# A change to a kernel

A Trainium2 kernel in Tile for eight cores. Each change is traced through the code before it is run; then its result is given, and at the end why.

## The inputs

From the reference program:

~~~python
D_MODEL = 2048
BATCH = 1
SEQ = 256
DEPTH = 2
HEAD_DIM = 64
BLOCK = 128
GROUP_WIDTH = D_MODEL // 4
MIX_WIDTH = 4 * GROUP_WIDTH
ROPE_THETA = 10000.0
NEG_INF = -1e30
LN_EPS = 1e-5
RMS_EPS = 1e-5
A_HEADS = GROUP_WIDTH // HEAD_DIM
A_KV_HEADS = 2
SWA_WINDOW = 128
B_HEADS = GROUP_WIDTH // (2 * HEAD_DIM)
B_VDIM = 2 * HEAD_DIM
C_HEADS = GROUP_WIDTH // HEAD_DIM
DILATION_PAIRS = ((128, 1), (512, 4), (2048, 16))
D_HEADS = GROUP_WIDTH // HEAD_DIM
IDX_HEADS = 8
IDX_DIM = 64
DSA_TOPK_MAX = 256
PEER_HEADS = 8
PEER_TOPK = 16
N_KEYS = 128
N_EXPERTS = N_KEYS * N_KEYS
PEER_QDIM = 256
PEER_HALF = PEER_QDIM // 2
PEER_BLOCK = 128
ALPHA = (2 * DEPTH) ** 0.25
BETA = (8 * DEPTH) ** -0.25
VALUE_SLOTS = (2, 5, 8, 11)
IN_WIDTH = sum(IN_SPLITS)
kernel_name = 'hybrid_headgroup_swa_diff_dilated_dsa_peer_deepnorm'
_drawn_inputs = setup_float32
def setup_float32(seed: int = 0) -> dict:
    key = jax.random.key(0)
    ks = jax.random.split(key, 14)
    f = jnp.float32
    offsets = np.concatenate([[0], np.cumsum(IN_SPLITS)])
    col_scale = np.ones((IN_WIDTH,), np.float32)
    for slot in VALUE_SLOTS:
        col_scale[offsets[slot]:offsets[slot + 1]] = BETA
    x = jax.random.normal(ks[0], (BATCH, SEQ, D_MODEL), f)
    w_in = jax.random.normal(ks[1], (DEPTH, D_MODEL, IN_WIDTH), f) * (D_MODEL ** -0.5) * jnp.asarray(col_scale)
    attn_sinks = 0.5 * jax.random.normal(ks[2], (DEPTH, A_HEADS), f)
    diff_lambda = 0.1 * jax.random.normal(ks[3], (DEPTH, 4, HEAD_DIM), f)
    diff_norm_g = 1.0 + 0.02 * jax.random.normal(ks[4], (DEPTH, B_VDIM), f)
    w_out = jax.random.normal(ks[5], (DEPTH, MIX_WIDTH, D_MODEL), f) * (MIX_WIDTH ** -0.5) * BETA
    ln1_g = 1.0 + 0.02 * jax.random.normal(ks[6], (DEPTH, D_MODEL), f)
    ln1_b = 0.02 * jax.random.normal(ks[7], (DEPTH, D_MODEL), f)
    peer_wq = jax.random.normal(ks[8], (DEPTH, D_MODEL, PEER_HEADS * PEER_QDIM), f) * (D_MODEL ** -0.5)
    peer_keys = jax.random.normal(ks[9], (DEPTH, PEER_HEADS, 2, N_KEYS, PEER_HALF), f) * (PEER_HALF ** -0.5)
    peer_u = jax.random.normal(ks[10], (DEPTH, N_EXPERTS, D_MODEL), f) * (D_MODEL ** -0.5)
    peer_v = jax.random.normal(ks[11], (DEPTH, N_EXPERTS, D_MODEL), f) * BETA * (PEER_HEADS ** -0.5)
    ln2_g = 1.0 + 0.02 * jax.random.normal(ks[12], (DEPTH, D_MODEL), f)
    ln2_b = 0.02 * jax.random.normal(ks[13], (DEPTH, D_MODEL), f)
    return {'x': x, 'w_in': w_in, 'attn_sinks': attn_sinks, 'diff_lambda': diff_lambda,
            'diff_norm_g': diff_norm_g, 'w_out': w_out, 'ln1_g': ln1_g, 'ln1_b': ln1_b,
            'peer_wq': peer_wq, 'peer_keys': peer_keys, 'peer_u': peer_u, 'peer_v': peer_v,
            'ln2_g': ln2_g, 'ln2_b': ln2_b}
def setup_float32(seed=0):
    import zlib
    import numpy as np
    out = dict(_drawn_inputs(seed))
    spreads = {}
    factors = {'attn_sinks': 8.0, 'diff_lambda': 5.29, 'diff_norm_g': 7.636}
    for name, (base, spread) in spreads.items():
        noise = np.random.default_rng([zlib.crc32(name.encode()), seed]).standard_normal(out[name].shape)
        drawn = base * np.exp(spread * noise) if base else spread * noise
        out[name] = __import__('jax').numpy.asarray(drawn.astype(out[name].dtype))
    for name, factor in factors.items():
        out[name] = (out[name] * factor).astype(out[name].dtype)
    return out
def setup_inputs():
    return {k: jnp.asarray(v).astype(jnp.bfloat16) for k, v in setup_float32(0).items()}
~~~

## The kernel

This version passes the check below. Parts that the changes do not touch are left out, as marked.

~~~python
import math
import ml_dtypes
import numpy as np
import concourse.bass as bass
from concourse import mybir
BF = mybir.dt.bfloat16
F32 = mybir.dt.float32
U32 = mybir.dt.uint32
AL = mybir.AluOpType
AF = mybir.ActivationFunctionType
AX = mybir.AxisListType
E = mybir.EngineType
GROUPS = [list(range(8))]
DEPTH = 2
ALPHA = (2 * DEPTH) ** 0.25
EPS = 1e-5
NEG = -1e30
MARK = -3e38
SCALE = 0.125
OFF = dict(aq=0, ak=512, av=640, bq=768, bk=1280, bv=1792, cq=2304, ck=2816, cv=3328,
           dq=3840, dk=4352, dv=4416, iq=4480, ik=4992, iw=5056)
TC = 16
def input_shard_spec():
    a = ("core_a", "core_b", "hbm")
    return {
        "peer_u": (None, a, None),
        "peer_v": (None, a, None),
        "peer_wq": (None, None, a),
        "peer_keys": (None, a, None, None, None),
    }
def _tables():
# ... lines 32 to 35 left out
    cos4, sin4 = np.tile(cos, (4, 1)), np.tile(sin, (4, 1))
# ... lines 37 to 45 left out
    d0, d1 = q - k0, q + 128 - k1
# ... lines 47 to 51 left out
    ident = np.eye(128)
    iota = np.tile(np.arange(128)[None, :], (128, 1))
    iota16 = np.tile(np.arange(16)[None, :], (128, 1))
# ... lines 55 to 57 left out
    at, parts, pos = {}, [], 0
    for k, v in cols.items():
        at[k] = (pos, pos + v.shape[1])
# ... lines 61 to 63 left out
def kernel(tc, ins, outs):
    nc = tc.nc
    pid = nc.sync.partition_id()
    at, table = _tables()
# ... lines 68 to 70 left out
    SYNC = mybir.DependencyInfo(mybir.DependencyClass.Sync, mybir.DependencyReason.DATA)
    from contextlib import ExitStack
    with ExitStack() as st:
        st.enter_context(tc.manual_schedule(engines={E.PE, E.Activation, E.DVE, E.Pool, E.SP}))
        cst = st.enter_context(tc.sbuf_pool(name="cst", bufs=1))
        wts = st.enter_context(tc.sbuf_pool(name="wts", bufs=1))
        ln = st.enter_context(tc.sbuf_pool(name="ln", bufs=1))
        ps = st.enter_context(tc.psum_pool(name="ps", bufs=1))
        def pst(name, tag, bufs, dt=F32):
            return ps.tile([128, 512 if dt == F32 else 1024], dt, name=name, tag=tag, bufs=bufs)
        def mm(name, dt=F32):
            return pst(name, "mm", 4, dt)
        def pa(name, dt=F32):
            return pst(name, "pa", 2, dt)
        def pb(name, dt=F32):
            return pst(name, "pb", 2, dt)
        ctab = cst.tile([128, table.shape[1]], BF, name="ctab_s")
        def C(k):
            return ctab[:, at[k][0]:at[k][1]]
        ident = C("ident")
        n0 = at["iota"][0]
        xt = [cst.tile([128, 8, 8, 32], BF, name=f"xt{h}") for h in range(2)]
        xrow = [wts.tile([128, 2048], BF, name=f"xrow{b}", tag="un", bufs=2) for b in range(2)]
        xown = wts.tile([32, 2048], BF, name="xown", tag="at")
        nc.scalar.dma_start(out=ctab[:, :n0], in_=cdram[:, :n0])
        for b in range(2):
            nc.sync.dma_start(out=xrow[b][:], in_=x[0, b * 128:(b + 1) * 128, :])
        nc.sync.dma_start(out=xown[:], in_=x[0, bass.ds(pid * 32, 32), :])
        chain = []
        def big(dst, src, depth=3):
            i = nc.sync.dma_start(out=dst, in_=src)
            if len(chain) >= depth:
                tc.add_manual_dep(i.ins, chain[-depth].ins.name, SYNC, reason="bounded prefetch")
            chain.append(i)
        base = cst.tile([128, 1], F32, name="base")
        eps = cst.tile([128, 1], F32, name="eps")
        nc.vector.memset(eps[:], EPS)
        lnrow = cst.tile([128, 128], BF, name="lnrow")
        lnp = cst.tile([128, DEPTH, 4, 16], BF, name="lnp")
        sinks = cst.tile([128, DEPTH, 1], BF, name="sinks")
        lamr = cst.tile([128, DEPTH, 256], BF, name="lamr")
        sgrow = cst.tile([DEPTH, 64], BF, name="sgrow")
        def xk(m):
            return xt[m // 8][:, :, m % 8, :]
        def load_params():
            for l in range(DEPTH):
                for i, k in enumerate(("ln1_g", "ln1_b", "ln2_g", "ln2_b")):
                    r = (l * 4 + i) * 16
                    nc.scalar.dma_start(out=lnrow[r:r + 16, :], in_=ins[k][l].rearrange("(m p) -> m p", p=128))
                nc.gpsimd.dma_start(out=lamr[:, l, :], in_=ins["diff_lambda"][l].rearrange("a b -> (a b)").unsqueeze(0).to_broadcast([128, 256]))
                nc.sync.dma_start(out=sinks[:, l, :],
                                  in_=ins["attn_sinks"][l, bass.ds(pid, 1)].unsqueeze(0).to_broadcast([128, 1]))
                nc.sync.dma_start(out=sgrow[l:l + 1, :], in_=ins["diff_norm_g"][l, bass.ds((pid % 2) * 64, 64)].unsqueeze(0))
            nc.sync.dma_start(out=base[:], in_=bdram[bass.ds(pid, 1), :].rearrange("a p -> p a"))
        def load_win(l, defer=None):
            w = {k: wts.tile([128, 16, n], BF, name=f"w{k}", tag=f"w{k}")
                 for k, n in (("2", 128), ("3", 200), ("0", 128), ("1", 128), ("v", 256), ("4", 128), ("5", 128))}
            def ld(k, c, o, n):
                src = w_in[l, :, o:o + n] if isinstance(o, int) else w_in[l, :, bass.ds(o, n)]
                def go():
                    big(w[k][:, :, c:c + n], src.rearrange("(m p) c -> p m c", p=128))
                if defer is None:
                    go()
                else:
                    defer.append(go)
            g, h, own = pid // 4, pid // 2, pid * 64
            ld("2", 0, OFF["dq"] + own, 64)
            ld("2", 64, OFF["iq"] + own, 64)
            ld("3", 0, OFF["dk"], 64)
            ld("3", 64, OFF["ik"], 72)
            ld("3", 136, OFF["dv"], 64)
            ld("4", 0, OFF["bq"] + h * 128, 128)
            ld("5", 0, OFF["bk"] + h * 128, 128)
            ld("v", 128, OFF["bv"] + own, 64)
            ld("v", 192, OFF["bv"] + h * 128 + 64 - (pid % 2) * 64, 64)
            ld("0", 0, OFF["aq"] + own, 64)
            ld("0", 64, OFF["cq"] + own, 64)
            ld("1", 0, OFF["ak"] + g * 64, 64)
            ld("1", 64, OFF["ck"] + own, 64)
            ld("v", 0, OFF["av"] + g * 64, 64)
            ld("v", 64, OFF["cv"] + own, 64)
            return w
        def load_wout(l):
            wo = wts.tile([128, 2, 2048], BF, name="wo", tag="wo")
            for j, hf, o in ((0, 0, 0), (0, 64, 1024), (1, 0, 512), (1, 64, 1536)):
                big(wo[hf:hf + 64, j, :], w_out[l, bass.ds(pid * 64 + o, 64), :])
            return wo
        def load_wq(l):
            wq = wts.tile([128, 16, 256], BF, name="wq", tag="wo")
            big(wq[:], ins["peer_wq"][l].rearrange("(m p) c -> p m c", p=128))
            return wq
        def load_un(l, j):
            un = wts.tile([128, 2, 2048], BF, name="un", tag="un", bufs=2)
            for a in range(2):
                i = 2 * j + a
                big(un[:, a, :], ins["peer_u"][l, i * 128:(i + 1) * 128, :])
            return un
        def load_v(l, s):
            v = wts.tile([128, 16, 256], BF, name="v", tag="slab", bufs=8)
            for a in range(2):
                big(v[:, 8 * a:8 * a + 8, :], ins["peer_v"][l, a * 1024:(a + 1) * 1024, s * 256:(s + 1) * 256].rearrange("(i p) d -> p i d", p=128))
            return v
        def all_gather(dst, src, pattern="R p f -> S p R f"):
            with tc.collective(replica_groups=GROUPS, shared_outs=[dst], sems=1) as cc:
                (recv,) = cc.sems
                inc = cc.remote_dma_broadcast_einops(dst, src, remote_sem=recv, repeat=pattern)
                cc.wait_inc(recv, inc, acquire=[dst])
        def exchange(dsts, srcs, **how):
            with tc.collective(replica_groups=GROUPS, shared_outs=dsts, sems=len(dsts)) as cc:
                sems = list(cc.sems)
                incs = [cc.remote_dma_broadcast_einops(d, a, remote_sem=r, **how) for d, a, r in zip(dsts, srcs, sems)]
                for d, r, n in zip(dsts, sems, incs):
                    cc.wait_inc(r, n, acquire=[d])
        def all_to_all(snd):
            rcv = [wts.tile([128, 8, 256], BF, name=f"rcv{h}", tag=f"rcv{h}") for h in range(2)]
            exchange([r[:] for r in rcv], [a[:].rearrange("p s m t -> p s (m t)") for a in snd], rearrange="R p S f -> S p R f")
            return rcv
        def send_tiles():
            return [wts.tile([128, 8, 8, 32], BF, name=f"snd{h}", tag=f"snd{h}") for h in range(2)]
# ... lines 190 to 192 left out
        xres = cst.tile([128, 16, 32], F32, name="xres")
# ... lines 194 to 209 left out
        ninv = cst.tile([128, 128], BF, name="ninv")
        nc.vector.tensor_scalar(out=ninv[:], in0=C("ones"), scalar1=1.0 / 2048, scalar2=None, op0=AL.mult)
        vinv = cst.tile([128, 128], BF, name="vinv")
        nc.vector.tensor_scalar(out=vinv[:], in0=C("ones"), scalar1=1.0 / 128, scalar2=None, op0=AL.mult)
        neglam = cst.tile([128, DEPTH], F32, name="neglam")
        sgain = cst.tile([64, DEPTH], F32, name="sgain")
        sinkf = cst.tile([128, DEPTH], F32, name="sinkf")
        nsink = cst.tile([128, DEPTH], F32, name="nsink")
        kts = [cst.tile([128, 2, 128], BF, name=f"kt{l}") for l in range(DEPTH)]
        def derive_params():
            pt = mm("pt", BF)
            nc.tensor.transpose(pt[:, 0:128], lnrow[:], ident)
            nc.tensor.transpose(pt[0:64, 128:128 + DEPTH], sgrow[:], ident[0:DEPTH, 0:DEPTH])
            nc.vector.tensor_copy(out=lnp[:].rearrange("p a b c -> p (a b c)"), in_=pt[:, 0:128])
            for l in range(DEPTH):
                lam_init = 0.8 - 0.6 * math.exp(-0.3 * l)
                pr = ln.tile([128, 2, 64], F32, name="pr")
                lv = lamr[:, l, :].rearrange("p (a b c) -> p a b c", a=2, b=2)
                nc.vector.tensor_tensor(out=pr[:], in0=lv[:, :, 0, :], in1=lv[:, :, 1, :], op=AL.mult)
                sm = ln.tile([128, 2], F32, name="sm")
                nc.vector.tensor_reduce(out=sm[:], in_=pr[:], axis=AX.X, op=AL.add)
                nc.scalar.activation(out=sm[:], in_=sm[:], func=AF.Exp)
                nc.vector.tensor_tensor(out=neglam[:, l:l + 1], in0=sm[:, 1:2], in1=sm[:, 0:1], op=AL.subtract)
                nc.vector.tensor_scalar(out=neglam[:, l:l + 1], in0=neglam[:, l:l + 1], scalar1=-lam_init, scalar2=None, op0=AL.add)
                nc.vector.tensor_scalar(out=sgain[:, l:l + 1], in0=pt[0:64, 128 + l:129 + l], scalar1=1.0 - lam_init, scalar2=None, op0=AL.mult)
                nc.vector.tensor_copy(out=sinkf[:, l:l + 1], in_=sinks[:, l, :])
                nc.vector.tensor_scalar(out=nsink[:, l:l + 1], in0=sinks[:, l, :], scalar1=-1.0, scalar2=None, op0=AL.mult)
        knt = wts.tile([128, DEPTH, 2, 128], BF, name="knt", tag="rcv0")
        kns = [knt[:, l] for l in range(DEPTH)]
        def late_loads():
            nc.scalar.dma_start(out=ctab[:, n0:], in_=cdram[:, n0:])
            for l in range(DEPTH):
                nc.scalar.dma_start(out=kns[l], in_=ins["peer_keys"][l, 0].rearrange("s n c -> n s c"))
        def late_consts():
            for l in range(DEPTH):
                kn = kns[l]
                pt = mm("pt", BF)
                for s in range(2):
                    nc.tensor.transpose(pt[:, s * 128:(s + 1) * 128], kn[:, s, :], ident)
                nc.vector.tensor_copy(out=kts[l][:].rearrange("p s n -> p (s n)"), in_=pt[:, 0:256])
        blks = [(0, 0, 128), (1, 128, 256)]
        def rr(*gens):
            live = list(gens)
            while live:
                for g in list(live):
                    try:
                        next(g)
                    except StopIteration:
                        live.remove(g)
        fills = []
        pre = {}
        def ut_slab(l, j, out, dve=True):
            un = pre.pop((l, j), None)
            if un is None:
                un = load_un(l, j)
            ut = wts.tile([128, 16, 256], BF, name="ut", tag="slab", bufs=8)
            for mq in range(4):
                pt = pa("ptu", BF) if mq % 2 else mm("ptu", BF)
                for k in range(4):
                    m = mq * 4 + k
                    for a in range(2):
                        nc.tensor.transpose(pt[:, k * 256 + a * 128:k * 256 + a * 128 + 128], un[:, a, m * 128:(m + 1) * 128], ident)
                dst = ut[:, mq * 4:mq * 4 + 4, :].rearrange("p m e -> p (m e)")
                if dve and mq % 2:
                    nc.vector.tensor_copy(out=dst, in_=pt[:])
                else:
                    nc.scalar.copy(out=dst, in_=pt[:])
            out.append(ut)
            if (l, j + 2) not in pre and j + 2 < 8:
                pre[(l, j + 2)] = load_un(l, j + 2)
        def fill(n, dve=True):
            while n and fills:
                fills.pop(0)(dve)
                n -= 1
        def queue_ut(l):
            out = []
            for j in range(2):
                if (l, j) not in pre:
                    pre[(l, j)] = load_un(l, j)
            for j in range(8):
                fills.append(lambda dve, j=j: ut_slab(l, j, out, dve))
            return out
        def add_ln(rcv, l, which, last=False):
            z = [ln.tile([128, 8, 32], F32, name=f"z{h}") for h in range(2)]
            zz = [ln.tile([128, 8, 64], BF, name=f"zz{h}") for h in range(2)]
            zp = [mm(f"zp{h}") for h in range(2)]
            stp = mm("stp")
            ms = [slice(0, 8), slice(8, 16)]
            for h in range(2):
                for r in range(8):
                    nc.tensor.matmul(zp[h][:, 0:256], lhsT=ident, rhs=rcv[h][:, r, :], start=(r == 0), stop=(r == 7))
                nc.vector.scalar_tensor_tensor(out=z[h][:].rearrange("p m t -> p (m t)"), in0=xres[:, ms[h], :].rearrange("p m t -> p (m t)"),
                                               scalar=ALPHA, in1=zp[h][:, 0:256], op0=AL.mult, op1=AL.add)
                nc.scalar.activation(out=zz[h][:, :, 32:64], in_=z[h][:], func=AF.Square)
                nc.vector.tensor_copy(out=zz[h][:, :, 0:32], in_=z[h][:])
            for m in range(16):
                nc.tensor.matmul(stp[:, 0:64], lhsT=ninv[:], rhs=zz[m // 8][:, m % 8, :], start=(m == 0), stop=(m == 15))
            sv = ln.tile([128, 3, 32], F32, name="sv")
            nc.vector.tensor_copy(out=sv[:, 0:2, :].rearrange("p a t -> p (a t)"), in_=stp[:, 0:64])
            nc.vector.tensor_tensor(out=sv[:, 2, :], in0=sv[:, 0, :], in1=sv[:, 0, :], op=AL.mult)
            nc.vector.tensor_tensor(out=sv[:, 2, :], in0=sv[:, 1, :], in1=sv[:, 2, :], op=AL.subtract)
            nc.scalar.activation(out=sv[:, 2, :], in_=sv[:, 2, :], func=AF.Ln, bias=eps[:])
            nc.scalar.activation(out=sv[:, 2, :], in_=sv[:, 2, :], func=AF.Exp, scale=-0.5)
            def bt(a):
                return a.unsqueeze(1).to_broadcast([128, 8, 32])
            def bm(i, h):
                return lnp[:, l, 2 * which + i, ms[h]].unsqueeze(2).to_broadcast([128, 8, 32])
            xo = [ln.tile([128, 8, 32], BF, name=f"xo{h}", bufs=2) for h in range(2)]
            for h in range(2):
                nc.vector.tensor_tensor(out=z[h][:], in0=z[h][:], in1=bt(sv[:, 0, :]), op=AL.subtract)
                nc.vector.tensor_tensor(out=z[h][:], in0=z[h][:], in1=bm(0, h), op=AL.mult)
            for h in range(2):
                nc.vector.tensor_tensor(out=z[h][:], in0=z[h][:], in1=bt(sv[:, 2, :]), op=AL.mult)
                nc.vector.tensor_tensor(out=xo[h][:], in0=z[h][:], in1=bm(1, h), op=AL.add)
            if not last:
                exchange([a[:].rearrange("p r m t -> p r (m t)") for a in xt], [a[:].rearrange("p m t -> p (m t)") for a in xo],
                         repeat="R p f -> S p R f")
                for h in range(2):
                    nc.vector.tensor_tensor(out=xres[:, ms[h], :], in0=z[h][:], in1=bm(1, h), op=AL.add)
            return xo
        def attention(l, w, wo, wk):
            rp = {}
            def proj(i, ptile):
                wt = w[str(i)]
                pp = ptile("pp")
                for m in range(16):
                    nc.tensor.matmul(pp[:, 0:256], lhsT=wt[:, m, 0:128], rhs=xk(m), start=(m == 0), stop=(m == 15))
                    if m % 4 == 3:
                        yield
                qb = wk.tile([128, 256], BF, name="qb")
                nc.scalar.copy(out=qb[:], in_=pp[:, 0:256])
                yield
                nc.tensor.matmul(pp[:, 256:512], lhsT=C("rot"), rhs=qb[:], start=True, stop=True)
                t1 = wk.tile([128, 256], BF, name="t1")
                nc.vector.tensor_tensor(out=t1[:], in0=qb[:], in1=C("cos"), op=AL.mult)
                yield
                t2 = wk.tile([128, 256], BF, name="t2")
                nc.vector.tensor_tensor(out=t2[:], in0=pp[:, 256:512], in1=C("sin"), op=AL.mult)
                r = wk.tile([128, 256], BF, name=f"rp{i}", bufs=1)
                nc.vector.tensor_tensor(out=r[:], in0=t1[:], in1=t2[:], op=AL.add)
                rp[i] = r
            def end(g):
                for _ in g:
                    pass
            xtc = wts.tile([128, 16, 8, 32], BF, name="xtc", tag="at")
            for h in range(2):
                nc.vector.tensor_copy(out=xtc[:, 8 * h:8 * h + 8], in_=xt[h][:].rearrange("p r m t -> p m r t"))
            def xc(m, b):
                return xtc[:, m, 4 * b:4 * b + 4, :].rearrange("p r t -> p (r t)")
            def step(g, n):
                for _ in range(n):
                    next(g, None)
# ... lines 362 to 365 left out
            iqa = wts.tile([128, 8, 256], BF, name="iqa", tag="iqa")
            all_gather(iqa[:], rp[2][:])
            step(g3, 3)
            vd = wk.tile([128, 2, 64], BF, name="vd", bufs=1)
            iw = wk.tile([128, 2, 8], F32, name="iw", bufs=1)
# ... lines 371 to 378 left out
            dg = [wts.tile([128, 8, 128], BF, name=f"dg{b}", tag=f"snd{b}") for b in range(2)]
            for h in range(8):
                nc.vector.tensor_scalar(out=dg[1][:, h, :], in0=ident, scalar1=iw[:, 1, h:h + 1], scalar2=None, op0=AL.mult)
            step(g4, 5)
            for h in range(8):
                nc.scalar.activation(out=dg[0][:, h, :], in_=ident, func=AF.Copy, scale=iw[:, 0, h:h + 1])
            vs = wk.tile([128, 2, 256], BF, name="vs", bufs=1)
            def vproj(c0):
                pv = mm("pvs")
                for b in range(2):
                    for m in range(16):
                        nc.tensor.matmul(pv[:, b * 128:(b + 1) * 128], lhsT=xc(m, b), rhs=w["v"][:, m, c0:c0 + 128], start=(m == 0), stop=(m == 15))
                        if m % 8 == 7:
                            yield
                nc.scalar.copy(out=vs[:, :, c0:c0 + 128], in_=pv[:, 0:256].rearrange("p (b c) -> p b c", b=2))
            nsel = wk.tile([128, 384], BF, name="nsel", bufs=1)
            scp = {}
            def index_scores(b, c0, nk):
                sc = scp[b] = mm("scp")
                per = 512 // nk
                n = 8 // per
                rps, rls = {}, {}
                def front(i):
                    rps[i] = pb("rps")
                    for j in range(per):
                        nc.tensor.matmul(rps[i][:, j * nk:(j + 1) * nk], lhsT=iqa[64:128, per * i + j, b * 128:(b + 1) * 128], rhs=rp[3][64:128, 0:nk], start=True, stop=True)
                    rls[i] = wk.tile([128, 512], BF, name="rl", bufs=3)
                    if i % 2 and b:
                        nc.vector.tensor_scalar(out=rls[i][:], in0=rps[i][:], scalar1=0.0, scalar2=None, op0=AL.max)
                    else:
                        nc.scalar.activation(out=rls[i][:], in_=rps[i][:], func=AF.Relu)
                front(0)
                nc.tensor.matmul(sc[:, 0:nk], lhsT=ident, rhs=C("causal")[:, c0:c0 + nk], start=True, stop=False)
                front(1)
                for i in range(n):
                    yield
                    for j in range(per):
                        h = per * i + j
                        nc.tensor.matmul(sc[:, 0:nk], lhsT=dg[b][:, h, :], rhs=rls[i][:, j * nk:(j + 1) * nk], start=False, stop=(h == 7))
                    if i + 2 < n:
                        front(i + 2)
            def top64(b, c0, nk):
                wrk = wk.tile([128, 256], F32, name="wrk")
                src = scp[b]
                for r in range(8):
                    m8 = wk.tile([128, 8], F32, name="m8")
                    nc.vector.max(out=m8[:], in_=src[:, 0:nk])
                    nc.vector.match_replace(out=wrk[:, 0:nk], in_to_replace=m8[:], in_values=src[:, 0:nk], imm_value=MARK)
                    src = wrk
                    yield
                nc.vector.tensor_scalar(out=nsel[:, c0:c0 + nk], in0=wrk[:, 0:nk], scalar1=-2e38, scalar2=NEG, op0=AL.is_gt, op1=AL.mult)
            mt = [wk.tile([128, 256], BF, name=f"mt{i}", bufs=1) for i in range(2)]
            def softmax(tg, qt, kt, r0, mask, out, extra=None, cnt=None, sink=False, sub=blks):
# ... lines 432 to 438 left out
                mx = wk.tile([128, 2], F32, name="mx" + tg, bufs=1)
                for b, c0, nk in sub:
                    nc.vector.tensor_reduce(out=mx[:, b:b + 1], in_=sp[:, c0:c0 + nk], axis=AX.X, op=AL.max)
                ng = wk.tile([128, 2], F32, name="ng" + tg, bufs=1)
# ... lines 443 to 448 left out
                p = wk.tile([128, 384], BF, name="p" + tg, bufs=1)
                sm = wk.tile([128, 2], F32, name="smx" + tg, bufs=1)
# ... lines 451 to 453 left out
                if sink:
                    es = wk.tile([128, 2], F32, name="es", bufs=1)
                    nc.scalar.activation(out=es[:], in_=ng[:], func=AF.Exp, bias=sinkf[:, l:l + 1])
                yield
                if cnt is not None:
                    p2 = wk.tile([128, 384], BF, name="pc" + tg, bufs=1)
# ... lines 460 to 465 left out
                rc = wk.tile([128, 2], F32, name="rc" + tg, bufs=1)
                nc.vector.reciprocal(out=rc[:, bs], in_=sm[:, bs])
                out.extend((p, rc))
            def norm(p, rc, sub=blks):
                for b, c0, nk in sub:
                    nc.vector.tensor_scalar(out=p[:, c0:c0 + nk], in0=p[:, c0:c0 + nk], scalar1=rc[:, b:b + 1], scalar2=None, op0=AL.mult)
            def ptrans(p, tg, js=(0, 1, 2)):
                pt = pa("ptp", BF)
                for j in js:
                    nc.tensor.transpose(pt[:, j * 128:(j + 1) * 128], p[:, j * 128:(j + 1) * 128], ident)
                t = wk.tile([128, 384], BF, name="pts" + tg, bufs=1)
                sl = slice(js[0] * 128, js[-1] * 128 + 128)
                nc.scalar.copy(out=t[:, sl], in_=pt[:, sl])
                return t
            def av(op, r0, nr, t, vv, v0, bb=(0, 1)):
                if 0 in bb:
                    nc.tensor.matmul(op[r0:r0 + nr, 0:128], lhsT=vv[:, 0, v0:v0 + nr], rhs=t[:, 0:128], start=True, stop=True)
                if 1 in bb:
                    nc.tensor.matmul(op[r0:r0 + nr, 128:256], lhsT=vv[:, 0, v0:v0 + nr], rhs=t[:, 128:256], start=True, stop=False)
                    nc.tensor.matmul(op[r0:r0 + nr, 128:256], lhsT=vv[:, 1, v0:v0 + nr], rhs=t[:, 256:384], start=False, stop=True)
            def chain_d(b):
                out = []
                yield from softmax(f"d{b}", rp[2], rp[3], 0, C("causal"), out, extra=nsel, sub=blks[b:b + 1])
                p, rc = out
                norm(p, rc, blks[b:b + 1])
                yield
                t = ptrans(p, f"d{b}", (0,) if b == 0 else (1, 2))
                yield
                op = pb("opd")
                av(op, 64, 64, t, vd, 0, (b,))
                yield
                cs = slice(b * 128, (b + 1) * 128)
                nc.scalar.copy(out=mt[1][64:128, cs], in_=op[64:128, cs])
            def chain_ac(tg, r0, **kw):
                out = []
                yield from softmax(tg, rp[0], rp[1], r0, C("swa") if r0 == 0 else C("dil"), out, **kw)
                p, rc = out
                norm(p, rc)
                yield
                t = ptrans(p, tg)
                yield
                op = pb("op" + tg)
                av(op, r0, 64, t, vs, r0)
                yield
                nc.scalar.copy(out=mt[0][r0:r0 + 64, :], in_=op[r0:r0 + 64, 0:256])
            def chain_b():
                o1, o2 = [], []
                s1 = softmax("b1", rp[4], rp[5], 0, C("causal"), o1)
                s2 = softmax("b2", rp[4], rp[5], 64, C("causal"), o2)
                for _ in range(3):
                    next(s1, None)
                    next(s2, None)
                    yield
                (p1, r1), (p2, r2) = o1, o2
                nc.vector.tensor_scalar(out=r2[:], in0=r2[:], scalar1=neglam[:, l:l + 1], scalar2=None, op0=AL.mult)
                norm(p1, r1)
                pd = wk.tile([128, 384], BF, name="pd", bufs=1)
                for b, c0, nk in blks:
                    nc.vector.scalar_tensor_tensor(out=pd[:, c0:c0 + nk], in0=p2[:, c0:c0 + nk], scalar=r2[:, b:b + 1], in1=p1[:, c0:c0 + nk],
                                                   op0=AL.mult, op1=AL.add)
                yield
                t = ptrans(pd, "b")
                yield
                op = pb("opb")
                av(op, 0, 128, t, vs, 128)
                sq = wk.tile([128, 256], BF, name="sq", bufs=1)
                nc.scalar.activation(out=sq[:], in_=op[:, 0:256], func=AF.Square)
                yield
                nc.tensor.matmul(op[:, 256:512], lhsT=vinv[:], rhs=sq[:], start=True, stop=True)
                rs = wk.tile([64, 256], F32, name="rs", bufs=1)
                nc.scalar.activation(out=rs[:], in_=op[0:64, 256:512], func=AF.Ln, bias=eps[0:64, :])
                nc.scalar.activation(out=rs[:], in_=rs[:], func=AF.Exp, scale=-0.5)
                yield
                nc.vector.scalar_tensor_tensor(out=mt[1][0:64, :], in0=op[0:64, 0:256], scalar=sgain[:, l:l + 1], in1=rs[:], op0=AL.mult, op1=AL.mult)
            def work():
                yield from g0
                yield from g1
                done["ac"] = True
                yield from vproj(0)
            done = {}
            def after(k, g):
                while k not in done:
                    yield
                yield from g
            def tops():
                yield from top64(*blks[1])
                done["d1"] = True
                yield from top64(*blks[0])
            def front():
                end(g4)
                yield from g5
                done["b"] = True
                yield from vproj(128)
            f = front()
            rr(index_scores(*blks[1]), f)
            if l == 0:
                derive_params()
            rr(index_scores(*blks[0]), f)
            if l == 0:
                late_loads()
            rr(tops(), f, after("b", chain_b()), after("d1", chain_d(1)), work(),
               after("ac", chain_ac("a", 0, sink=True)), after("ac", chain_ac("c", 64, cnt=C("cnt"))))
            if l == 0:
                late_consts()
            d0 = chain_d(0)
            next(d0)
            yps = {}
            def ypass(mp, q, j):
                if q == 0 and j == 0:
                    yps[mp] = mm("yp") if mp < 4 else pa("yp")
                if 1:
                    cs = slice((2 * mp + j) * 128, (2 * mp + j + 1) * 128)
                    nc.tensor.matmul(yps[mp][:, j * 256:(j + 1) * 256], lhsT=wo[:, q, cs], rhs=mt[q][:], start=(q == 0), stop=(q == 1))
            for mp in range(4):
                ypass(mp, 0, 0)
            end(d0)
            snd = send_tiles()
            for mp in range(8):
                if mp >= 4:
# ... lines 585 to 595 left out
        def peer(l, uts, wq, wk):
            qt = wk.tile([128, 2, 256], BF, name="qt", bufs=1)
            def qproj(s):
                qp = mm("qp")
                for m in range(16):
                    nc.tensor.matmul(qp[:, 0:256], lhsT=wq[:, m, s * 128:(s + 1) * 128], rhs=xk(m), start=(m == 0), stop=(m == 15))
                nc.scalar.copy(out=qt[:, s, :], in_=qp[:, 0:256])
            def top16(src, n, vals, idx):
                nc.vector.max(out=vals[:, 0:8], in_=src)
                wt = wk.tile([128, 256], F32, name="wrk")
                nc.vector.match_replace(out=wt[:, 0:n], in_to_replace=vals[:, 0:8], in_values=src, imm_value=MARK)
                nc.vector.max(out=vals[:, 8:16], in_=wt[:, 0:n])
                nc.vector.max_index(out=idx[:, 0:8], in_max=vals[:, 0:8], in_values=src)
                nc.vector.max_index(out=idx[:, 8:16], in_max=vals[:, 8:16], in_values=wt[:, 0:n])
# ... lines 610 to 612 left out
            def key_scores(b):
                sp = mm("ksp")
                for s in range(2):
                    nc.tensor.matmul(sp[:, s * 128:(s + 1) * 128], lhsT=qt[:, s, b * 128:(b + 1) * 128], rhs=kts[l][:, s, :], start=True, stop=True)
                ks = ksd[b] = wk.tile([128, 256], F32, name="ks")
                nc.scalar.copy(out=ks[:], in_=sp[:, 0:256])
            def select(b):
                ks = ksd[b]
                v16 = wk.tile([128, 2, 16], F32, name="v16")
                i16 = wk.tile([128, 2, 16], U32, name="i16")
                c16 = wk.tile([128, 16], F32, name="c16")
                p16 = wk.tile([128, 16], U32, name="p16")
                for s in range(2):
                    top16(ks[:, s * 128:(s + 1) * 128], 128, v16[:, s, :], i16[:, s, :])
                cd = wk.tile([128, 16, 16], F32, name="cd")
# ... lines 628 to 630 left out
                ngc = wk.tile([128, 1], F32, name="ngc")
                nc.vector.tensor_scalar(out=ngc[:], in0=c16[:, 0:1], scalar1=-1.0, scalar2=None, op0=AL.mult)
                ge = wk.tile([128, 16], F32, name="ge")
                gs = wk.tile([128, 1], F32, name="gs")
                nc.scalar.activation(out=ge[:], in_=c16[:], func=AF.Exp, bias=ngc[:], accum_out=gs[:])
                selp = wk.tile([128, 3, 16], BF, name="selp")
                ib = wk.tile([128, 2, 16], BF, name="ib")
                nc.vector.tensor_copy(out=ib[:], in_=i16[:])
                ab = wk.tile([128, 2, 16], U32, name="ab")
                nc.vector.tensor_scalar(out=ab[:, 0], in0=p16[:], scalar1=4, scalar2=None, op0=AL.logical_shift_right)
                nc.vector.tensor_scalar(out=ab[:, 1], in0=p16[:], scalar1=15, scalar2=None, op0=AL.bitwise_and)
                abf = wk.tile([128, 2, 16], BF, name="abf")
                nc.vector.tensor_copy(out=abf[:], in_=ab[:])
                oh = wk.tile([128, 2, 16, 16], BF, name="oh16")
# ... lines 645 to 648 left out
                sx = wk.tile([128, 32], F32, name="sx")
                nc.vector.tensor_reduce(out=sx[:], in_=oh[:].rearrange("p s k j -> p (s k) j"), axis=AX.X, op=AL.add)
                nc.vector.tensor_copy(out=selp[:, 0:2].rearrange("p s k -> p (s k)"), in_=sx[:])
                gr = wk.tile([128, 1], F32, name="gr")
                nc.vector.reciprocal(out=gr[:], in_=gs[:])
                nc.vector.tensor_scalar(out=selp[:, 2, :], in0=ge[:], scalar1=gr[:], scalar2=None, op0=AL.mult)
                sela = selas[b] = wk.tile([128, 8, 48], BF, name="sela")
                all_gather(sela[:], selp[:].rearrange("p a k -> p (a k)"))
            hh = [wts.tile([128, 8, 256], BF, name=f"hh{q}", tag=f"rcv{q}") for q in range(2)]
            hps = {}
            def hidden(i):
                if i % 2 == 0:
                    if len(uts) <= i // 2:
                        fill(1, dve=False)
                    hps[0] = pa("hp")
                hp, a = hps[0], i % 2
                for m in range(16):
                    nc.tensor.matmul(hp[:, a * 256:(a + 1) * 256], lhsT=uts[i // 2][:, m, a * 128:(a + 1) * 128], rhs=xk(m), start=(m == 0), stop=(m == 15))
                if a:
                    nc.scalar.activation(out=hh[i // 8][:, i % 8 - 1:i % 8 + 1, :].rearrange("p i t -> p (i t)"), in_=hp[:], func=AF.Gelu)
                    vsl.append(load_v(l, i // 2))
                    more(2)
            at_ = wts.tile([128, 2, 16, 128], BF, name="at", tag="at")
            iot = C("iota").rearrange("p (a b) -> p a b", b=2)
            w1a = wts.tile([128, 2, 16, 128], BF, name="w1", tag="wo")
            sTs, gps, vsl, s2s = {}, {}, [], {}
            def stage_sel(b):
                sa = selas[b][:].rearrange("p r (a k) -> p a r k", a=3)
                sp = pb("selt", BF)
                for a in range(3):
                    stg = wk.tile([128, 8, 16], BF, name="stg", bufs=3)
                    nc.vector.tensor_copy(out=stg[:], in_=sa[:, a])
                    nc.tensor.transpose(sp[:, a * 128:(a + 1) * 128], stg[:].rearrange("p r k -> p (r k)"), ident)
                sT = sTs[b] = wk.tile([128, 3, 128], BF, name="sT")
                nc.vector.tensor_scalar(out=sT[:, 0, :], in0=sp[:, 0:128], scalar1=base[:], scalar2=None, op0=AL.subtract)
                nc.vector.tensor_copy(out=sT[:, 2, :], in_=sp[:, 256:384])
                s2 = s2s[b] = wk.tile([128, 128, 2], BF, name="s2")
                nc.vector.tensor_copy(out=s2[:], in_=sp[:, 128:256].unsqueeze(2).to_broadcast([128, 128, 2]))
            def weights(b):
                w1, sT = w1a[:, b], sTs[b]
                for i in range(16):
                    nc.vector.tensor_scalar(out=w1[:, i, :], in0=sT[:, 0, :], scalar1=float(i), scalar2=None, op0=AL.is_equal)
                nc.vector.tensor_tensor(out=w1, in0=w1, in1=sT[:, 2, :].unsqueeze(1).to_broadcast([128, 16, 128]), op=AL.mult)
            def gates(b, c):
                w1, sT = w1a[:, b], sTs[b]
                oh = wk.tile([128, TC, 64, 2], BF, name="oh", bufs=3)
                nc.vector.tensor_tensor(out=oh[:], in0=s2s[b][:, c * TC:(c + 1) * TC, :].unsqueeze(2).to_broadcast([128, TC, 64, 2]),
                                        in1=iot.unsqueeze(1).to_broadcast([128, TC, 64, 2]), op=AL.is_equal)
                if c % 2 == 0:
                    gps[0] = pb("gp")
                gp = gps[0]
                for t in range(TC):
                    tt = (c % 2) * TC + t
                    nc.tensor.matmul(gp[:, tt * 16:(tt + 1) * 16], lhsT=oh[:, t].rearrange("p a b -> p (a b)"), rhs=w1[:, :, c * TC + t], start=True, stop=True)
                if c % 2:
                    sl = slice((c - 1) * TC, (c + 1) * TC)
                    nc.scalar.copy(out=at_[:, b, :, sl], in_=gp[:].rearrange("p (t i) -> p i t", i=16))
            snd = send_tiles()
            def activate(b):
                for q in range(2):
                    isl = slice(8 * q, 8 * q + 8)
                    nc.vector.tensor_tensor(out=at_[:, b, isl, :], in0=at_[:, b, isl, :], in1=hh[q][:, :, b * 128:(b + 1) * 128], op=AL.mult)
            yps = {}
            def combine(b, m):
                if m % 4 == 0:
                    yps[0] = mm("yp")
                yp, k = yps[0], m % 4
                for i in range(16):
                    nc.tensor.matmul(yp[:, k * 128:(k + 1) * 128], lhsT=vsl[m // 2][:, i, (m % 2) * 128:(m % 2 + 1) * 128], rhs=at_[:, b, i, :], start=(i == 0), stop=(i == 15))
                if k == 3:
                    nc.scalar.copy(out=snd[m // 8][:, 4 * b:4 * b + 4, m % 8 - 3:m % 8 + 1, :].rearrange("p s m t -> p m s t"),
                                   in_=yp[:].rearrange("p (m s t) -> p m s t", m=4, s=4))
            def more(n):
                while n and later:
                    later.pop(0)()
                    n -= 1
            qproj(0)
            qproj(1)
            more(5)
            hidden(0)
            key_scores(0)
            key_scores(1)
# ... lines 731 to 751 left out
            activate(0)
            for m in range(16):
                combine(0, m)
                if m % 2 == 1 and m < 12:
                    gates(1, 2 + m // 2)
            nc.scalar.preload_act_table_set("natural_log_exp_and_others")
            activate(1)
# ... lines 759 to 762 left out
        uts = None
        later = []
        for l in range(DEPTH):
            wo = load_wout(l)
            if l == 0:
                uts = queue_ut(0)
            with tc.sbuf_pool(name=f"wa{l}", bufs=2, reuse_waits="tile") as wk:
                rcv = attention(l, win, wo, wk)
            wq = load_wq(l)
            if l + 1 < DEPTH:
                win = load_win(l + 1, later)
            fill(2)
            add_ln(rcv, l, 0)
            fill(2)
            with tc.sbuf_pool(name=f"wp{l}", bufs=2, reuse_waits="tile") as wk:
                rcv = peer(l, uts, wq, wk)
            if l + 1 < DEPTH:
                uts = queue_ut(l + 1)
                fill(2)
            xo = add_ln(rcv, l, 1, last=(l + 1 == DEPTH))
            fill(2)
        fp = mm("fp", BF)
        for m in range(16):
            q, j = divmod(m, 4)
            nc.tensor.transpose(fp[32 * q:32 * q + 32, j * 128:(j + 1) * 128], xo[m // 8][:, m % 8, :], ident)
        fin = ln.tile([128, 512], BF, name="fin")
        nc.scalar.copy(out=fin[:], in_=fp[:, 0:512])
        fall = wts.tile([128, 8, 512], BF, name="fall", tag="at")
# ... lines 791 to 795 left out
~~~

## The check

Each version is built for the chip and then run in the instruction-level simulator with its race detector on. The run must end, and the outputs must be finite and agree with the reference within bounds. A version can fail by a data race, a semaphore race, a deadlock, NaN or inf, wrong values, a read of memory that it has not written, or a refusal by the build. The simulator fills memory that was never written with NaN and refuses most reads of bytes that still belong to an earlier tile. Tile gives a tile its slot at its first write; tiles of one tag take their slots in the order in which the code first writes them, while other ready work may be reordered; a deadlock over slots is found when the kernel is built.

## Change 1, to the kernel above

~~~diff
--- before.py
+++ after.py
@@ -97,8 +97,12 @@
             nc.sync.dma_start(out=xrow[b][:], in_=x[0, b * 128:(b + 1) * 128, :])
         nc.sync.dma_start(out=xown[:], in_=x[0, bass.ds(pid * 32, 32), :])
         chain = []
+        gate = [None]
         def big(dst, src, depth=3):
             i = nc.sync.dma_start(out=dst, in_=src)
+            if gate[0] is not None:
+                tc.add_manual_dep(i.ins, gate[0].ins.name, SYNC, reason="bulk load behind the exchange")
+                gate[0] = None
             if len(chain) >= depth:
                 tc.add_manual_dep(i.ins, chain[-depth].ins.name, SYNC, reason="bounded prefetch")
             chain.append(i)
@@ -141,12 +145,12 @@
             ld("3", 136, OFF["dv"], 64)
             ld("4", 0, OFF["bq"] + h * 128, 128)
             ld("5", 0, OFF["bk"] + h * 128, 128)
-            ld("v", 128, OFF["bv"] + own, 64)
-            ld("v", 192, OFF["bv"] + h * 128 + 64 - (pid % 2) * 64, 64)
             ld("0", 0, OFF["aq"] + own, 64)
             ld("0", 64, OFF["cq"] + own, 64)
             ld("1", 0, OFF["ak"] + g * 64, 64)
             ld("1", 64, OFF["ck"] + own, 64)
+            ld("v", 128, OFF["bv"] + own, 64)
+            ld("v", 192, OFF["bv"] + h * 128 + 64 - (pid % 2) * 64, 64)
             ld("v", 0, OFF["av"] + g * 64, 64)
             ld("v", 64, OFF["cv"] + own, 64)
             return w
@@ -258,10 +262,9 @@
                         live.remove(g)
         fills = []
         pre = {}
-        def ut_slab(l, j, out, dve=True):
-            un = pre.pop((l, j), None)
-            if un is None:
-                un = load_un(l, j)
+        held = []
+        def ut_slab(l, j, out, dve, hold):
+            un = pre.pop((l, j))
             ut = wts.tile([128, 16, 256], BF, name="ut", tag="slab", bufs=8)
             for mq in range(4):
                 pt = pa("ptu", BF) if mq % 2 else mm("ptu", BF)
@@ -274,20 +277,35 @@
                     nc.vector.tensor_copy(out=dst, in_=pt[:])
                 else:
                     nc.scalar.copy(out=dst, in_=pt[:])
+                if mq < 3:
+                    yield
             out.append(ut)
-            if (l, j + 2) not in pre and j + 2 < 8:
+            def go():
                 pre[(l, j + 2)] = load_un(l, j + 2)
-        def fill(n, dve=True):
-            while n and fills:
-                fills.pop(0)(dve)
-                n -= 1
+            if j + 2 < 8:
+                if hold:
+                    held.append(go)
+                else:
+                    go()
+        def flush(inst):
+            if held:
+                gate[0] = inst
+            while held:
+                held.pop(0)()
+        def slab(dve=True, hold=False):
+            if fills:
+                yield from fills.pop(0)(dve, hold)
+        def fill(n, dve=True, hold=False):
+            for _ in range(n):
+                for _ in slab(dve, hold):
+                    pass
         def queue_ut(l):
             out = []
             for j in range(2):
                 if (l, j) not in pre:
                     pre[(l, j)] = load_un(l, j)
             for j in range(8):
-                fills.append(lambda dve, j=j: ut_slab(l, j, out, dve))
+                fills.append(lambda dve, hold, j=j: ut_slab(l, j, out, dve, hold))
             return out
         def add_ln(rcv, l, which, last=False):
             z = [ln.tile([128, 8, 32], F32, name=f"z{h}") for h in range(2)]
@@ -333,7 +351,9 @@
                 wt = w[str(i)]
                 pp = ptile("pp")
                 for m in range(16):
-                    nc.tensor.matmul(pp[:, 0:256], lhsT=wt[:, m, 0:128], rhs=xk(m), start=(m == 0), stop=(m == 15))
+                    mi = nc.tensor.matmul(pp[:, 0:256], lhsT=wt[:, m, 0:128], rhs=xk(m), start=(m == 0), stop=(m == 15))
+                    if i == 2 and m == 8:
+                        flush(mi)
                     if m % 4 == 3:
                         yield
                 qb = wk.tile([128, 256], BF, name="qb")
@@ -380,8 +400,6 @@
             for h in range(8):
                 nc.vector.tensor_scalar(out=dg[1][:, h, :], in0=ident, scalar1=iw[:, 1, h:h + 1], scalar2=None, op0=AL.mult)
             step(g4, 5)
-            for h in range(8):
-                nc.scalar.activation(out=dg[0][:, h, :], in_=ident, func=AF.Copy, scale=iw[:, 0, h:h + 1])
             vs = wk.tile([128, 2, 256], BF, name="vs", bufs=1)
             def vproj(c0):
                 pv = mm("pvs")
@@ -393,6 +411,7 @@
                 nc.scalar.copy(out=vs[:, :, c0:c0 + 128], in_=pv[:, 0:256].rearrange("p (b c) -> p b c", b=2))
             nsel = wk.tile([128, 384], BF, name="nsel", bufs=1)
             scp = {}
+            mark = [None]
             def index_scores(b, c0, nk):
                 sc = scp[b] = mm("scp")
                 per = 512 // nk
@@ -401,7 +420,7 @@
                 def front(i):
                     rps[i] = pb("rps")
                     for j in range(per):
-                        nc.tensor.matmul(rps[i][:, j * nk:(j + 1) * nk], lhsT=iqa[64:128, per * i + j, b * 128:(b + 1) * 128], rhs=rp[3][64:128, 0:nk], start=True, stop=True)
+                        mark[0] = nc.tensor.matmul(rps[i][:, j * nk:(j + 1) * nk], lhsT=iqa[64:128, per * i + j, b * 128:(b + 1) * 128], rhs=rp[3][64:128, 0:nk], start=True, stop=True)
                     rls[i] = wk.tile([128, 512], BF, name="rl", bufs=3)
                     if i % 2 and b:
                         nc.vector.tensor_scalar(out=rls[i][:], in0=rps[i][:], scalar1=0.0, scalar2=None, op0=AL.max)
@@ -537,11 +556,6 @@
                 nc.scalar.activation(out=rs[:], in_=rs[:], func=AF.Exp, scale=-0.5)
                 yield
                 nc.vector.scalar_tensor_tensor(out=mt[1][0:64, :], in0=op[0:64, 0:256], scalar=sgain[:, l:l + 1], in1=rs[:], op0=AL.mult, op1=AL.mult)
-            def work():
-                yield from g0
-                yield from g1
-                done["ac"] = True
-                yield from vproj(0)
             done = {}
             def after(k, g):
                 while k not in done:
@@ -555,15 +569,29 @@
                 end(g4)
                 yield from g5
                 done["b"] = True
+                yield from g0
+                yield from g1
+                done["ac"] = True
                 yield from vproj(128)
+                yield from vproj(0)
             f = front()
-            rr(index_scores(*blks[1]), f)
+            ix = index_scores(*blks[1])
+            next(ix)
+            if wo is None:
+                gate[0] = mark[0]
+                wo = load_wout(l)
+            rr(ix, f, f)
             if l == 0:
                 derive_params()
+            for h in range(8):
+                if h % 2:
+                    nc.scalar.activation(out=dg[0][:, h, :], in_=ident, func=AF.Copy, scale=iw[:, 0, h:h + 1])
+                else:
+                    nc.vector.tensor_scalar(out=dg[0][:, h, :], in0=ident, scalar1=iw[:, 0, h:h + 1], scalar2=None, op0=AL.mult)
             rr(index_scores(*blks[0]), f)
             if l == 0:
                 late_loads()
-            rr(tops(), f, after("b", chain_b()), after("d1", chain_d(1)), work(),
+            rr(tops(), f, f, after("b", chain_b()), after("d1", chain_d(1)),
                after("ac", chain_ac("a", 0, sink=True)), after("ac", chain_ac("c", 64, cnt=C("cnt"))))
             if l == 0:
                 late_consts()
@@ -576,9 +604,10 @@
                 if 1:
                     cs = slice((2 * mp + j) * 128, (2 * mp + j + 1) * 128)
                     nc.tensor.matmul(yps[mp][:, j * 256:(j + 1) * 256], lhsT=wo[:, q, cs], rhs=mt[q][:], start=(q == 0), stop=(q == 1))
+            fg = slab(dve=False)
+            rr(d0, fg)
             for mp in range(4):
                 ypass(mp, 0, 0)
-            end(d0)
             snd = send_tiles()
             for mp in range(8):
                 if mp >= 4:
@@ -598,7 +627,9 @@
             def qproj(s):
                 qp = mm("qp")
                 for m in range(16):
-                    nc.tensor.matmul(qp[:, 0:256], lhsT=wq[:, m, s * 128:(s + 1) * 128], rhs=xk(m), start=(m == 0), stop=(m == 15))
+                    mi = nc.tensor.matmul(qp[:, 0:256], lhsT=wq[:, m, s * 128:(s + 1) * 128], rhs=xk(m), start=(m == 0), stop=(m == 15))
+                    if s == 0 and m == 8:
+                        flush(mi)
                 nc.scalar.copy(out=qt[:, s, :], in_=qp[:, 0:256])
             def top16(src, n, vals, idx):
                 nc.vector.max(out=vals[:, 0:8], in_=src)
@@ -667,7 +698,7 @@
                 if a:
                     nc.scalar.activation(out=hh[i // 8][:, i % 8 - 1:i % 8 + 1, :].rearrange("p i t -> p (i t)"), in_=hp[:], func=AF.Gelu)
                     vsl.append(load_v(l, i // 2))
-                    more(2)
+                    more(1)
             at_ = wts.tile([128, 2, 16, 128], BF, name="at", tag="at")
             iot = C("iota").rearrange("p (a b) -> p a b", b=2)
             w1a = wts.tile([128, 2, 16, 128], BF, name="w1", tag="wo")
@@ -724,7 +755,6 @@
                     n -= 1
             qproj(0)
             qproj(1)
-            more(5)
             hidden(0)
             key_scores(0)
             key_scores(1)
@@ -752,6 +782,8 @@
             activate(0)
             for m in range(16):
                 combine(0, m)
+                if m % 2 == 0:
+                    more(1)
                 if m % 2 == 1 and m < 12:
                     gates(1, 2 + m // 2)
             nc.scalar.preload_act_table_set("natural_log_exp_and_others")
@@ -763,7 +795,7 @@
         uts = None
         later = []
         for l in range(DEPTH):
-            wo = load_wout(l)
+            wo = load_wout(l) if l == 0 else None
             if l == 0:
                 uts = queue_ut(0)
             with tc.sbuf_pool(name=f"wa{l}", bufs=2, reuse_waits="tile") as wk:
@@ -773,14 +805,14 @@
                 win = load_win(l + 1, later)
             fill(2)
             add_ln(rcv, l, 0)
-            fill(2)
+            fill(2, hold=True)
             with tc.sbuf_pool(name=f"wp{l}", bufs=2, reuse_waits="tile") as wk:
                 rcv = peer(l, uts, wq, wk)
             if l + 1 < DEPTH:
                 uts = queue_ut(l + 1)
                 fill(2)
             xo = add_ln(rcv, l, 1, last=(l + 1 == DEPTH))
-            fill(2)
+            fill(2, hold=True)
         fp = mm("fp", BF)
         for m in range(16):
             q, j = divmod(m, 4)
~~~

### Trace

**Step 1. The hunks in order.**
- `gate` and `big`: an optional Sync dependency on the first bulk DMA after the gate is set.
- `load_win`: the two `bv` loads of "v" move behind "0" and "1".
- `ut_slab` becomes a generator; `pre.pop` loses its fallback; `held`, `flush`, `slab` and a new `fill` appear. Tags are "un" (2) and "slab" (8).
- `proj`: `flush(mi)` at i=2, m=8.
- `dg[0]` (tag snd0) is written later, partly on VectorE.
- `mark` records the last `rps` matmul.
- `work()` goes; g0, g1 and `vproj(0)` join `front()`; the rr lists change.
- `wo` for l=1 is loaded inside `attention`.
- `rr(d0, fg)` comes before the first `ypass` calls.
- `qproj` flushes; `more` counts become 1 per odd `hidden` and 1 per even m in `combine`.
- The main loop holds the second `fill` pair.

**Step 2. Can `pre.pop((l, j))` miss?** For l=0, `queue_ut` loads 0 and 1. `fg` does slab 0 and loads 2. `fill(2)` does 1 and 2 and loads 3 and 4. `fill(2, hold=True)` does 3 and 4 and holds 5 and 6. `qproj(0)` at m=8 flushes both. `hidden(10)` does 5 and loads 7; `hidden(12)` does 6 and `hidden(14)` does 7. For l=1, slabs 0 and 1 load 2 and 3; slabs 2 and 3 hold 4 and 5, flushed in `proj`; slab 4 runs in `fg`, and 5, 6 and 7 follow. Every key exists when popped.

**Step 3. Slab slots, l=0.** Five ut tiles, then v0, v1, v2 fill eight. v3 follows ut0's release and v4 follows ut1's. At v6 the live tiles are v0..v5 and ut6, so one slot is free. At v7 the live tiles are v0..v6, with ut7 already read by `hidden(15)`. This closes with slots taken from a free pool.

**Step 4. Does a gate wait on later work?** The flushed `un` loads wait on `qproj` m=8 or `proj` m=8. Those matmuls need `wq` or `w2`, issued earlier on the sync queue, and the exchanged `xt`. The `wo` load waits on `mark[0]`, the last matmul of `front(1)`, which `next(ix)` has already issued. Its inputs `iqa` and `rp[3]` come from earlier code. `wo` is a local of `attention`, so `ypass` sees the new value. Closed.

**Step 5. Are all 15 `ld` calls of layer 1 made?** Eight odd `hidden` calls and eight even m give 16. Closed by `if m % 2 == 0: more(1)`.

**Step 6. `dg[0]`.** Block 1 reads `dg[1]`. `dg[0]` is written before `rr(index_scores(*blks[0]), f)`. VectorE and ScalarE write bf16 in SBUF with an fp32 [P,1] scalar. Closed.

**Step 7. The double `f`.** `rr` loops `while live`, so `rr(ix, f, f)` runs `f` to its end. The generator stops once for each entry, and each stop removes one entry. So g5, g0, g1, `vproj(128)` and `vproj(0)` are complete before `derive_params()`, and `vs` is fully written before any `av`. The read is safe. There is a consequence: `done["b"]` and `done["ac"]` are both set before the large `rr` starts.

**Step 8. What runs side by side in the large `rr`?** Previously `work()` needed six yields for g0 and six for g1, so chains a and c began around round 13, after chain b had ended. Now b, a and c all begin in round 1. The list order per round is tops, f, f, b, d1, a, c. d1 waits until tops finishes block 1, about round 9.

**Step 9. The yields of `softmax`.** One is printed, after `es`; others may be in the omitted lines. `chain_b` makes three `next` calls on each softmax and then unpacks `o1, o2`, so there are at most two yields. Three calls match exactly two yields, the third call finishing it. That count is an inference from `for _ in range(3)`.

**Step 10. The rounds with two yields.**
- a and c: rounds 1 and 2 softmax, 3 `norm`, 4 `ptrans`, 5 `op = pb(...)` with `av`, 6 `nc.scalar.copy(out=mt[0]...)`.
- b: rounds 1 to 3 softmax, 4 `pd`, 5 `ptrans`, 6 `op = pb("opb")`, `av` and `sq`, 7 `vinv` with Ln and Exp, 8 the `mt[1]` write.

**Step 11. Do two `pb` slots carry this?** In round 5, `opa` and `opc` are first written and take both slots; the `rps` tiles are already read. In round 6, b comes before a. Its `av(op, 0, 128, ...)` needs a third slot. The earliest release is chain a's copy of `opa`, later in the same round.

**Step 12. Can that copy run?** ScalarE's code order in round 6 is `nc.scalar.activation(out=sq[:], in_=op[:, 0:256], func=AF.Square)`, then a's copy, then c's. `sq` waits for opb's `av`; `av` waits for the slot of `opa` or `opc`; both slots are freed by copies behind `sq`. The Trainium skill's PSUM page states that the ScalarE queue is strict FIFO, and `manual_schedule(engines={... E.Activation ...})` names that engine, so code order is taken as its queue order. The cycle closes: sq → av(opb) → slot → copy(opa) → sq. First writes in code order put opb third, so it cannot be served earlier.

**Step 13. Correction of certainty in step 12.** If softmax had only one yield, a and c would copy in round 5 and opb in round 6 would find free slots. The finding therefore depends on the second, unprinted yield, and on ScalarE work not being reordered. The score tiles in the omitted softmax lines cannot be counted, since their tag is not shown.

**Step 14. The former code at this place.** With a's `av` near round 17, its copy near 18, b ended by round 8, and d1's `opd` near round 13, never more than two `pb` tiles were held with a release behind a dependent. The removed `work()` delay kept this apart.

**Step 15. The remainder.** `rr(d0, fg)`: each slab step writes and reads one `pt` within the step, and the four `mm` tiles of `yp` are first written afterwards. The moved projections use `rot`, `cos` and `sin`, as g2 does. Both close.

**Step 16. Weighing.** The data paths, the `pre` keys and the gates close. The one open fault is the slot cycle on tag "pb" in the first layer's large `rr`, certain under two softmax yields and a fixed ScalarE order. The forecast is a deadlock over slots, found when the kernel is built.

Verdict before the run: it deadlocks (chance of passing: 37 in 100).

### Result

The version deadlocked.

~~~text
concourse.bass_interp.DeadlockException: Deadlock detected!
Tile un_886 (needed by I-887, InstDMACopy from kernel.py::102) is waiting for a slot of tag 'un' (without tag= or offset=, a tile's tag is its name) of pool 'wts' (bufs=2); all of that tag's slots are held by un_241, un_244.
Tile rcv0_940 (needed by I-942, InstRemoteDMABroadcastHostgenTriggerAnt from kernel.py::183) is waiting for a slot of tag 'rcv0' (without tag= or offset=, a tile's tag is its name) of pool 'wts' (bufs=1); all of that tag's slots are held by knt_235.
Tile opb_748 (needed by I-749, InstMatmult from kernel.py::501) is waiting for a slot of tag 'pb' of pool 'ps' (bufs=2); all of that tag's slots are held by opa_737, opc_741.
If the tiles on a line above must be live at the same time, raise bufs= for their tag or give some of them another tag.
Core 0, ins I-750, InstMatmult from kernel.py::503 deadlocked waiting for instruction I-749, InstMatmult from kernel.py::501 to start in instruction I-750
Core 0, ins I-751, InstMatmult from kernel.py::504 deadlocked waiting for instruction I-749, InstMatmult from kernel.py::501 to start in instruction I-751
Core 0, ins I-751, InstMatmult from kernel.py::504 deadlocked waiting for instruction I-750, InstMatmult from kernel.py::503 to start in instruction I-751
Core 0, ins I-753, InstActivation from kernel.py::551 deadlocked waiting for instruction I-749, InstMatmult from kernel.py::501 to complete in instruction I-753
Core 0, ins I-753, InstActivation from kernel.py::551 deadlocked waiting for instruction I-751, InstMatmult from kernel.py::504 to complete in instruction I-753
Core 0, ins I-754, InstTensorCopy from kernel.py::529 deadlocked waiting for instruction I-753, InstActivation from kernel.py::551 to start in instruction I-754
Core 0, ins I-755, InstTensorCopy from kernel.py::529 deadlocked waiting for instruction I-754, InstTensorCopy from kernel.py::529 to start in instruction I-755
[cut]
~~~

## Trying a fix

Step 12 found it. `opb_748` is the third "pb" tile behind `opa_737` and `opc_741`; Square I-753 precedes the freeing copies I-754 and I-755. `opb` must come after both copies: one more round in `chain_b` supplies that and keeps the new chain order.

~~~diff
--- before.py
+++ after.py
@@ -546,4 +546,5 @@
                 t = ptrans(pd, "b")
                 yield
+                yield
                 op = pb("opb")
                 av(op, 0, 128, t, vs, 128)
~~~

`opb` moves to round 7, behind both round 6 copies in the ScalarE order, so its slot is freed by earlier code. `chain_b` then ends in round 9, before d1 writes `opd` around round 13; no more than two "pb" tiles are needed at once. The waiting `t` has its own SBUF buffer. The remaining risk is a later fault in the slab, gate or flush paths that this deadlock hid; the recounted slots close there, so passing is likely. Chance of passing: 83 in 100.

The patched version passed the check.

The run confirms that the patch cures the deadlock and shows no second fault; the patched version was not run on a chip. "`opb` must come after both copies" is too strong: one freed slot serves `opb`, so one copy ahead of `sq` is enough. Round 6 of the copies and round 13 of `opd` rest on the yield count that step 9 inferred; rounds 7 and 9 of `chain_b` do not, since its printed `for _ in range(3)` yields three times in any case. Chain b gives up one round of interleaving. Dropping the `yield` before the copy in `chain_ac` is another place to mend.

## Why change 1 failed

The deciding rule is that tiles of one tag take slots in first-write order and that ScalarE issues in code order. The slot rule comes from the checker's description, and the message shows both orders. The message's lines on `un_886` and `rcv0_940` are consequences: the transposes that read the tiles holding those slots, in `ut_slab` and `late_consts`, stand in code behind the blocked matmul I-749.

The original kernel has the same `yield` between `av` and the copy. There `work()` set `done["ac"]` only after g0 and g1, so opb was first written before opa and opc, and `sq` did not wait for a slot that their copies had to free.

On a chip. The build stops while the instructions are being ordered, so no program exists and nothing reaches a chip.

The trace in hindsight. The forecast was right, by the reported cause. Steps 11 and 12 decided it, and both hold.

Step 9 inferred two softmax yields from `for _ in range(3)`; one of them is in left-out lines. The result supports that: with one yield, a and c would have copied in round 5, before opb was written in round 6. Step 13's doubt about ScalarE reordering is settled by I-754 waiting for I-753 to start. Step 8's "six yields for g0 and six for g1" recounts from `proj` (four, plus two). Step 14's rounds assume that neither generator was advanced in left-out lines.

To carry over. When a change starts interleaved chains earlier, list per round each first write of a shared tag and the last use that frees its slot. Where a first write finds all slots of the tag taken, check that at least one freeing use does not itself stand, on an in-order engine, behind an instruction that waits for that write.
